# A change to a kernel

A Trainium2 kernel in raw Bass. Each change is traced through the code before it is run; then its result is given, and at the end why.

## The inputs

From the reference program:

~~~python
D_MODEL = 1024
BATCH = 1
SEQ = 512
DEPTH = 2
N_EVEN = (DEPTH + 1) // 2
N_ODD = DEPTH // 2
HEAD_DIM = 64
D_CONV_A = D_MODEL // 2
N_FOX_HEADS = (D_MODEL // 2) // HEAD_DIM
D_FOX = N_FOX_HEADS * HEAD_DIM
SHORT_CONV_WIDTH = 3
CONFORMER_CONV_WIDTH = 31
BLOCK_Q = 128
_FF_RAW = -(-8 * D_MODEL // 3)
D_FF = -(-_FF_RAW // 256) * 256
RMS_EPS = 1e-6
LN_EPS = 1e-5
OFF_GB = 0
OFF_GC = OFF_GB + D_CONV_A
OFF_XA = OFF_GC + D_CONV_A
OFF_Q = OFF_XA + D_CONV_A
OFF_K = OFF_Q + D_FOX
OFF_V = OFF_K + D_FOX
OFF_F = OFF_V + D_FOX
D_IN_EVEN = OFF_F + N_FOX_HEADS
N_A_LAYERS = DEPTH // 2
N_B_LAYERS = DEPTH - N_A_LAYERS
HG_EXPAND = 128
HG_HEADS = D_MODEL // HG_EXPAND
HG_DV = D_MODEL // HG_HEADS
HG_CHUNK = 32
ATT_HEAD_DIM = 64
ATT_Q_HEADS = D_MODEL // ATT_HEAD_DIM
ATT_KV_HEADS = 2
ATT_GROUP = ATT_Q_HEADS // ATT_KV_HEADS
WINDOW = 128
D_FF_2 = 2816
CONV_WIDTH = 3
EPS = 1e-6
F32 = jnp.float32
_drawn_inputs = setup_inputs
def setup_inputs(seed=0):
    out = dict(first_inputs(seed))
    for name, value in second_inputs(seed + 1).items():
        if name != "x":
            out[name + "_2"] = value
    return out
def setup_inputs(seed=0):
    import zlib
    import numpy as np
    out = dict(_drawn_inputs(seed))
    spreads = {}
    factors = {'b_pw1': 4.04,
     'ln_b': 4.315,
     'hg_norm_2': 6.962,
     'hg_lb_logits_2': 8.0,
     'hg_out_norm_2': 8.0,
     'kv_norm_2': 8.0,
     'attn_norm_2': 8.0,
     'attn_sinks_2': 8.0,
     'ffn_norm_2': 5.213,
     'ffn_conv_b_2': 8.0,
     'final_norm_2': 2.837}
    for name, (base, spread) in spreads.items():
        noise = np.random.default_rng([zlib.crc32(name.encode()), seed]).standard_normal(out[name].shape)
        drawn = base * np.exp(spread * noise) if base else spread * noise
        out[name] = __import__('jax').numpy.asarray(drawn.astype(out[name].dtype))
    for name, factor in factors.items():
        out[name] = (out[name] * factor).astype(out[name].dtype)
    return out
~~~

## The kernel

This version passes the check below. Parts that the changes do not touch are left out, as marked.

~~~python
from contextlib import ExitStack
import concourse.bass as bass
from concourse import mybir
F32 = mybir.dt.float32
F32R = mybir.dt.float32r
U32 = mybir.dt.uint32
ALU = mybir.AluOpType
ACT = mybir.ActivationFunctionType
AX_X = mybir.AxisListType.X
P = 128
T = 512
D = 1024
KC = D // P
TT = T // P
FF = 2816
FC = FF // P
FOX_HEADS, FOX_DIM = 8, 64
HG_HEADS = 8
SWA_HEADS, SWA_DIM, WINDOW = 16, 64, 128
SHORT_TAPS, LONG_TAPS, FFN_TAPS = 3, 31, 3
RMS_EPS, LN_EPS = 1e-6, 1e-5
LOW_ROW = 32
NEVER = -1e30
LEVELS = (1, 2, 4, 8, 16, 32, 64)
# ... lines 25 to 39 stand in the diff
    ("c_fq", 16), ("c_i", 8), ("c_g", 8), ("c_out", 8), ("c_ffn_in", 2 * FC), ("c_ffn_out", FC),
    ("d_kv", 2), ("d_q", 8), ("d_out", 8), ("d_ffn_in", 2 * FC), ("d_ffn_out", FC),
)
def starts(parts):
    at, out = 0, {}
    for name, n in parts:
        out[name] = at
        at += n
    return out, at
SLOT, N_SLOTS = starts(SLOT_PARTS)
VEC_PARTS = (
    ("mix_pre", 16), ("mix_post", 16), ("ffn_pre", 16), ("ffn_post", 16),
    ("w_forget", KC * FOX_HEADS), ("b_forget", 1), ("short_conv", SHORT_TAPS * 4),
    ("b_pw1", 16), ("w_dw", LONG_TAPS * KC), ("b_dw", KC), ("ln_g", KC), ("ln_b", KC), ("b_pw2", KC),
    ("hg_norm", KC), ("lb_logits", 2 * KC), ("hg_out_norm", 1), ("kv_norm", KC), ("attn_norm", KC),
    ("sinks", SWA_HEADS), ("ffn_norm_2", 2 * KC), ("ffn_conv_w", 2 * FFN_TAPS * FC), ("ffn_conv_b", 2 * FC),
    ("final_norm", KC),
)
# ... lines 58 to 65 stand in the diff
POST, _ = starts([(s, DVE_NORMS) for s in LATE[:4]])
SUM, _ = starts([(s, 1) for s in STATS])
USED, _ = starts([(s, KC) for s in DIRECT])
RS, _ = starts([(s, HG_HEADS if s == "c_head" else 1) for s in ORDER])
SPLITS = ("a_pre", "a_gate", "a_fpre", "b_pre", "b_ln", "b_fpre", "c_pre", "c_out", "c_fpre", "d_kv", "d_q", "d_fpre")
SPLIT, _ = starts([(s, 4 if s == "a_gate" else KC) for s in SPLITS])
VALUE, _ = starts([("a_gate", 4), ("b_ln", KC), ("c_out", KC)])
TOK, _ = starts([(s, 1) for s in ("a_pre", "c_pre")])
RESID, _ = starts([(s, KC) for s in ("a_mix", "a_ffn", "b_mix", "b_ffn", "c_mix", "c_ffn", "d_mix", "d_ffn")])
NORMED, _ = starts([(s, KC - DVE_NORMS) for s in ("a_mix", "a_ffn", "b_mix", "b_ffn")])
MADE, _ = starts([(s, KC) for s in ("a_mix", "a_ffn", "b_mix", "b_ffn")])
# ... lines 77 to 106 stand in the diff
            return where.enter_context(nc.sbuf_tensor(name, shape, dt))
        def sem(name):
            return ctx.enter_context(nc.semaphore(name))
        h = sb("h", [P, KC, T], F32)
        with ExitStack() as one:
            m = sb("m", [P, KC, T], F32, one)
        u_hi = sb("u_hi", [P, KC, T], F32R)
        u_lo = sb("u_lo", [P, KC, T], F32R)
        with ExitStack() as landing:
            raw = sb("raw", [P, RING, D], F32, landing)
        w_lo = sb("w_lo", [P, RING, D], F32R)
        w_hi = sb("w_hi", [P, RING, D], F32R)
        sq = sb("sq", [P, 2, T], F32)
        ut = sb("ut", [P, 2, T], F32)
        acc = sb("acc", [P, T], F32)
# ... lines 122 to 124 left out
        ident = identity[:, :]
        ones = sb("ones", [P, P], F32)
# ... lines 127 to 130 left out
        with ExitStack() as fox:
# ... lines 132 to 140 left out
            with ExitStack() as early:
# ... lines 142 to 147 left out
            ident_r = sb("ident_r", [P, P], F32R, fox)
            select = sb("select", [P, FOX_HEADS, P], F32R, fox)
# ... lines 150 to 169 stand in the diff
                cq = sb("cq", [P, HG_HEADS, T], F32, qk)
                ck = sb("ck", [P, HG_HEADS, T], F32, qk)
# ... lines 172 to 174 left out
            cv = sb("cv", [P, TT, D], F32, hgrn)
# ... lines 176 to 186 left out
            ds_ = sb("ds", [P, 2, TT, 2, 2 * WINDOW], F32, swa)
# ... lines 188 to 191 left out
        with ExitStack() as ffn:
# ... lines 193 to 195 left out
        bank = [ctx.enter_context(nc.psum_tensor(f"bank{i}", [P, T], F32)) for i in range(8)]
        STAT, TOK_STAT = bank[4], bank[5]
        raw_landed = [sem(f"raw_landed{j}") for j in range(RING)]
        hi_ready, w_ready, slot_done = sem("hi_ready"), sem("w_ready"), sem("slot_done")
        x_landed = [sem(f"x_landed{c}") for c in range(KC)]
# ... lines 201 to 208 stand in the diff
        made_ready, normed_0, normed, h_ready = (sem(n) for n in ("made_ready", "normed_0", "normed", "h_ready"))
        out_full = sem("out_full")
        gate_ready, ht_ready, hh_ready, hid_ready = sem("gate_ready"), sem("ht_ready"), sem("hh_ready"), sem("hid_ready")
        gconv0_ready, gconv_ready = sem("gconv0_ready"), sem("gconv_ready")
        scaled_out, y_ready, yp_ready, y_stored = (sem(n) for n in ("scaled_out", "y_ready", "yp_ready", "y_stored"))
        a_evac, f_full, f_read, f_exp, f_ln, logf, c_ready = (sem(n) for n in (
            "a_evac", "f_full", "f_read", "f_exp", "f_ln", "logf", "c_ready"))
        gc_evac, gc_ready, z_ready, sconv = sem("gc_evac"), sem("gc_ready"), sem("z_ready"), sem("sconv")
        qk_evac, qkh_ready, qkl_ready, f_evac, c_high, c_low, zeroed, rounded = (sem(n) for n in ("qk_evac", "qkh_ready", "qkl_ready", "f_evac", "c_high", "c_low", "zeroed", "rounded"))
        tok_full, tok_ln, tok_ready = sem("tok_full"), sem("tok_ln"), sem("tok_ready")
        scores_ready, max_ready, exp_ready, inv_ready, p_ready = (sem(n) for n in (
# ... lines 220 to 227 stand in the diff
            "level_full", "level_kept", "upd", "pv_part", "far_full", "far_kept", "co_full", "co_evac", "cg_mul"))
        d_kv_evac, d_vt_full, d_kv_ready, dk_low, d_q_evac, dq_high, dq_low = (sem(n) for n in (
            "d_kv_evac", "d_vt_full", "d_kv_ready", "dk_low", "d_q_evac", "dq_high", "dq_low"))
        ds_full, ds_ready, ds_max, ds_m, ds_nm, ds_exp, ds_sink, ds_den, ds_p = (sem(n) for n in (
            "ds_full", "ds_ready", "ds_max", "ds_m", "ds_nm", "ds_exp", "ds_sink", "ds_den", "ds_p"))
        dpt_full, dpt_ready, do_ready, doh_ready, dol_ready = (sem(n) for n in (
            "dpt_full", "dpt_ready", "do_ready", "doh_ready", "dol_ready"))
        def col(name, i=0, n=1):
            return vec[:, VEC[name] + i:VEC[name] + i + n]
        def window_bank(n, e):
            return bank[4 + 2 * e + n // 2][:, 2 * WINDOW * (n % 2):2 * WINDOW * (n % 2 + 1)]
        def rows_of(e):
            return slice(64 * e, 64 * e + 64)
        def window_small(c):
            at = 32 * (c % 2)
            return tuple(small[:, at + 8 * i:at + 8 * i + 8] for i in range(4))
        def pre_gain(split, c):
            name, at = {"a_pre": ("mix_pre", 0), "b_pre": ("mix_pre", KC), "c_pre": ("hg_norm", 0), "d_kv": ("kv_norm", 0),
                        "d_q": ("attn_norm", 0), "a_fpre": ("ffn_pre", 0), "b_fpre": ("ffn_pre", KC),
                        "c_fpre": ("ffn_norm_2", 0), "d_fpre": ("ffn_norm_2", KC)}[split]
            return col(name, at + c)
# ... lines 249 to 255 stand in the diff
        def ffn_full(eng, l, n):
            half, c = n // 4, n % 4
            if c < 3:
                eng.wait_ge(out_full, FULL[l] + 3 * half + c + 1)
            else:
                eng.wait_ge(slot_done, SLOT[f"{l}_ffn_out"] + HALF * (half + 1))
# ... lines 262 to 264 left out
        def _(sp):
            def load(s, j, n):
                sp.dma_start(raw[:, j, :], weights[n]).then_inc(raw_landed[j], 16)
            def load_x(c):
                sp.dma_start(h[:, c, :], x_t[:, c, :]).then_inc(x_landed[c], 16)
            sp.dma_start(vec[:, 0:KC], vectors[:, 0:KC]).then_inc(gain_landed, 16)
            load(0, 0, 0)
            load_x(0)
            load(1, 1, 1)
            for c in range(1, KC):
                load_x(c)
            load(2, 2, 2)
            sp.dma_start(vec[:, KC:], vectors[:, KC:]).then_inc(vec_landed, 16)
            load(3, 3, 3)
# ... lines 279 to 292 stand in the diff
                else:
                    sp.wait_ge(y_ready, DVE_LAST.index(c) + 1)
                sp.dma_start(out_t[:, c, :], m[:, c, :]).then_inc(y_stored, 16)
            sp.wait_ge(y_stored, 16 * KC)
        @block.gpsimd
        def _(pool):
            def low_part(s, j):
                pool.wait_ge(hi_ready, s + 1)
                pool.tensor_tensor(w_lo[:, j, :], raw[:, j, :], w_hi[:, j, :].bitcast(F32), ALU.subtract)\
                    .then_inc(w_ready, 1)
            def low_parts(a, b):
                if b - a >= RING:
                    with pool.Fori(0, (b - a) // RING) as i:
                        for n in range(RING):
                            low_part(RING * i + a + n, (a + n) % RING)
                for s in range(b - (b - a) % RING, b):
                    low_part(s, s % RING)
            def norm_output(stat):
                pool.wait_ge(rs_ready, RS[stat] + 1)
# ... lines 312 to 352 stand in the diff
            norm_output("b_fpost")
            low_parts(SLOT["c_fq"] + AHEAD - 1, N_SLOTS)
# ... lines 355 to 359 left out
        def _(pe):
            def product(out, wh, wl, xh, xl, start, stop):
                pe.matmul(out, wh, xh, start=start, stop=False)
                pe.matmul(out, wh, xl, start=False, stop=False)
                return pe.matmul(out, wl, xh, start=False, stop=stop)
            def weight(part, j, k, n=P):
                return part[:, j, k * n:(k + 1) * n]
            def chunk(s, i, out, xh, xl, ready=None, ks=range(KC)):
                j = s % RING
                pe.wait_ge(w_ready, s + RING * i + 1)
                for k in ks:
                    if ready:
                        ready(k)
                    last = product(out, weight(w_hi, j, k), weight(w_lo, j, k), xh[:, k, :], xl[:, k, :],
                                   k == 0, k == KC - 1)
                if ks[-1] == KC - 1:
                    last.then_inc(slot_done, 1)
            def two_chunks(s, outs, xh, xl, ready, ready_hi=None):
                pe.wait_ge(w_ready, s + 2)
                for k in range(KC):
# ... lines 380 to 389 left out
                    for e in range(2):
                        j = (s + e) % RING
                        last = product(outs[e][:, :], weight(w_hi, j, k), weight(w_lo, j, k), xh[:, k, :], xl[:, k, :],
# ... lines 393 to 395 left out
            def token_major(s, banks, first, final, free=None):
                j = s % RING
                pe.wait_ge(w_ready, s + 1)
                for t in range(TT):
                    if free:
                        free(t)
                    for k in range(2):
                        xs = slice(t * P, (t + 1) * P)
                        kk = 2 * first + k
                        last = product(banks[t][:, :], u_hi[:, kk, xs], u_lo[:, kk, xs],
# ... lines 406 to 408 left out
            def mean_square(name):
                if name in LATE:
                    pe.wait_ge(acc_ready, ACC[name] + KC - 2)
                    pe.matmul(STAT[:, :], ones[:, :], acc[:, :], start=True, stop=False)
                    pe.wait_ge(sq_ready, SQ[name] + KC)
                    pe.matmul(STAT[:, :], ones[:, :], sq[:, (KC - 1) % 2, :], start=False, stop=True).then_inc(sum_full, 1)
                else:
                    pe.wait_ge(acc_ready, ACC[name] + KC - 1)
                    pe.matmul(STAT[:, :], ones[:, :], acc[:, :], start=True, stop=True).then_inc(sum_full, 1)
                if name in TOK:
                    for t in range(TT):
                        last = pe.matmul(TOK_STAT[:, t:t + 1], acc[:, t * P:(t + 1) * P], ones[:, 0:1], start=True, stop=True)
                    last.then_inc(tok_full, 1)
# ... lines 422 to 521 left out
            def attend(hd, between):
                r = slice(64 * (hd % 2), 64 * (hd % 2) + 64)
                pe.wait_ge(p_ready, 4 * hd + 4)
                for kt in range(TT):
                    for qb in range(kt, TT):
                        last = pe.transpose(bank[4 + kt][:, qb * P:(qb + 1) * P], ap[:, qb, kt * P:(kt + 1) * P], ident)
# ... lines 528 to 531 left out
                for kt in range(TT):
                    pe.wait_ge(pt_ready, 4 * hd + kt + 1)
                    last = pe.matmul(bank[3][r, kt * P:T], av[:, kt, hd * FOX_DIM:(hd + 1) * FOX_DIM],
# ... lines 535 to 565 left out
            post_norm("a_post", SLOT["a_ffn_in"])
# ... lines 567 to 600 stand in the diff
            post_norm("b_fpost", SLOT["c_fq"])
            two_chunks(SLOT["c_fq"], bank[0:2], u_hi, u_lo, normed_input("c_pre"), high_input("c_pre"))
            for n in range(2, 16):
                if n >= 4:
                    pe.wait_ge(c_evac, n - 3)
                chunk(SLOT["c_fq"] + n, 0, bank[n % 4][:, :], u_hi, u_lo)
                if n == 2:
                    mean_square("c_pre")
# ... lines 609 to 634 left out
            for g in range(2):
                for lv in range(N_LEVEL):
# ... lines 637 to 639 left out
                    for e in range(4):
# ... lines 641 to 648 left out
                        for t in range(TT):
# ... lines 650 to 655 left out
                            last = pe.matmul(out, ck[:, hd, s], queries, start=True, stop=True)
# ... lines 657 to 788 left out
        def _(act):
            def log_table(n):
                act.activation(spare[:, n:n + 1], ones[:, 0:1], ACT.Ln)
# ... lines 792 to 799 left out
            def square(name, c, src, bias=0.0):
                if c >= 2:
                    if name in DIRECT:
                        act.wait_ge(sq_used, USED[name] + c - 1)
                    else:
                        act.wait_ge(acc_ready, ACC[name] + max(c - 2, 1))
                act.activation(sq[:, c % 2, :], src, ACT.Square, bias=bias).then_inc(sq_ready, 1)
            def root(name, i=0, src=STAT, scale=1.0 / D, e=0, to=rs):
                n = RS[name] + i
                if name in SUM:
                    act.wait_ge(sum_full, SUM[name] + 1)
                act.activation(to[:, :], src[:, :], ACT.Ln, bias=eps[:, e:e + 1], scale=scale).then_inc(rs_ln, 1)
                if name in TOK:
                    act.wait_ge(tok_full, TOK[name] + 1)
                    act.activation(rs_tok[:, :], TOK_STAT[:, 0:TT], ACT.Ln, bias=eps[:, e:e + 1], scale=scale).then_inc(tok_ln, 1)
                act.wait_ge(rs_ln, n + 1)
                act.activation(to[:, :], to[:, :], ACT.Exp, scale=-0.5).then_inc(rs_ready, 1)
                if name in TOK:
                    act.wait_ge(tok_ln, TOK[name] + 1)
                    act.activation(rs_tok[:, :], rs_tok[:, :], ACT.Exp, scale=-0.5).then_inc(tok_ready, 1)
# ... lines 820 to 923 left out
            for hd in range(FOX_HEADS):
# ... lines 925 to 937 left out
                for kt in range(TT):
                    act.wait_ge(pt_full, 4 * hd + kt + 1)
                    after(act, o_ready, hd)
                    act.activation(apt[:, kt, kt * P:T], bank[4 + kt][:, kt * P:T], ACT.Copy).then_inc(pt_ready, 1)
                conv_over(slots[-1])
                if hd % 2:
                    act.wait_ge(o_ready, hd + 1)
                    act.activation(acat_hi[:, 4 + hd // 2, :], bank[3][:, :], ACT.Copy).then_inc(oh_ready, 1)
            log_table(6)
# ... lines 947 to 949 left out
            feed_forward("a", None)
# ... lines 951 to 1011 stand in the diff
                act.wait_ge(u_ready, n - 1)
                for dst, done in ((by_hi[:, c, :], uh_ready), (ut[:, v % 2, :], ut_ready)):
                    act.activation(dst, by[:, c, :], ACT.Silu, bias=col("ln_b", c), scale=col("ln_g", c)).then_inc(done, 1)
            log_table(7)
            square_out("b_out", "b_post", lambda n: col("b_pw2", n))
# ... lines 1017 to 1026 left out
            for n in range(16):
# ... lines 1028 to 1031 left out
                if n % 2:
                    act.activation(cq[:, c, :], ut[:, c % 2, :], ACT.Sigmoid).then_inc(c_sig, 1)
# ... lines 1034 to 1049 left out
            def head_norm(hd):
                src = bank[2 + hd % 2] if hd < 4 else bank[hd]
# ... lines 1052 to 1159 left out
        def _(dve):
# ... lines 1161 to 1315 left out
            for hd in range(FOX_HEADS):
# ... lines 1317 to 1328 left out
                for n in range(hd * 12 // 8, (hd + 1) * 12 // 8):
# ... lines 1330 to 1336 left out
                    if kind == 1:
# ... lines 1338 to 1342 left out
                        for i, tap in enumerate((2, 1, 0)):
                            w = col("short_conv", tap * 4 + c)
                            if i == 0:
                                ins = dve.tensor_scalar(ay[:, :], az[:, tap:tap + T], w, None, ALU.mult)
                            else:
                                dve.wait_ge(sconv, 4 * c + i)
                                ins = dve.scalar_tensor_tensor(out=ay[:, :], in0=az[:, tap:tap + T], scalar=w,
                                                               in1=ay[:, :], op0=ALU.mult, op1=ALU.add)
                            ins.then_inc(sconv, 1)
# ... lines 1352 to 1357 left out
                if hd % 2:
                    c = 4 + hd // 2
                    dve.wait_ge(oh_ready, hd // 2 + 1)
                    dve.tensor_tensor(acat_lo[:, c, :], bank[3][:, :], acat_hi[:, c, :].bitcast(F32), ALU.subtract)\
                       .then_inc(ol_ready, 1)
            keep_out("a_out", "a_post")
            norm_add("a_mix", "mix_post", 0, "a_fpre", "a_fpre")
            feed_forward("a", None)
# ... lines 1366 to 1412 stand in the diff
            norm_add("b_mix", "mix_post", KC, "b_fpre", "b_fpre")
            feed_forward("b", None)
            keep_ffn("b", "b_fpost")
            norm_add("b_ffn", "ffn_post", KC, "c_pre", "c_pre")
            l0, l1, e0, e1 = col("lb_logits", 0, KC), col("lb_logits", KC, KC), small[:, 16:24], small[:, 24:32]
# ... lines 1418 to 1420 left out
            dve.tensor_tensor(e0, l0, top, ALU.subtract).then_inc(lb_step, 1)
            dve.tensor_tensor(e1, l1, top, ALU.subtract).then_inc(lb_step, 1)
            dve.wait_ge(lb_step, 4)
            dve.tensor_tensor(top, e0, e1, ALU.add).then_inc(lb_step, 1)
# ... lines 1425 to 1429 left out
            dve.tensor_scalar(rest, lb, -1.0, 1.0, ALU.mult, ALU.add).then_inc(lb_step, 1)
# ... lines 1431 to 1634 left out
    before = 0 if lv <= 1 else 4 + 12 * (lv - 2)
    return per_group * g + before + (e + 1 if lv == 1 else 3 * e + 2)
def kernel(**inputs):
# ... lines 1638 to 1663 left out
    weights = np.concatenate(slots)
# ... lines 1665 to 1670 left out
    vectors = np.concatenate([
        columns(a["norm_mix_pre"]), columns(a["norm_mix_post"]), columns(a["norm_ffn_pre"]), columns(a["norm_ffn_post"]),
        forget, b_forget, columns(a["w_short_conv"][0]), columns(a["b_pw1"]), columns(a["w_dw"][0]), columns(a["b_dw"]),
        columns(a["ln_g"]), columns(a["ln_b"]), columns(a["b_pw2"]), columns(a["hg_norm_2"]), columns(a["hg_lb_logits_2"]),
        columns(a["hg_out_norm_2"]), columns(a["kv_norm_2"]), columns(a["attn_norm_2"]),
        np.broadcast_to(a["attn_sinks_2"], (P, SWA_HEADS)), columns(a["ffn_norm_2"]), columns(a["ffn_conv_w_2"]),
# ... lines 1677 to 1680 left out
    squares = np.concatenate([np.eye(P), np.where(colm <= row, 0.0, NEVER),
                              np.where((far >= 0) & (far < WINDOW), far, -NEVER)], 1).astype(np.float32)
# ... lines 1683 to 1693 left out
    for name, v in arrays.items():
        arrays[name] = v = np.ascontiguousarray(v)
        args.append(nc.dram_tensor(f"{name}_dram", v.shape, mybir.dt.from_np(v.dtype), kind="ExternalInput").ap())
    args.append(nc.dram_tensor("out_dram", (P, KC, T), F32, kind="ExternalOutput").ap())
# ... lines 1698 to 1701 left out
~~~

## The check

Each version is built for the chip and then run in the instruction-level simulator with its race detector on. The run must end, and the outputs must be finite and agree with the reference within bounds. A version can fail by a data race, a semaphore race, a deadlock, NaN or inf, wrong values, a read of memory that it has not written, or a refusal by the build. The simulator fills memory that was never written with NaN and refuses most reads of bytes that still belong to an earlier tile. The race detector takes semaphore waits and drains, with what follows from them, as order. Queue order serves between TensorE's matmuls and transposes, except in the row-tile case below; on another engine it does not order a compute instruction's write after an earlier compute instruction's read, whatever the distance. It also counts as data races, when nothing orders them, two engines on one PSUM bank and 32-partition quadrant, reads included; two matmuls from different row tiles of one tiling mode into one bank and quadrant; and two Pool instructions in which different Q7 cores both read or both write the same 16 partitions, the cores being counted from each operand's start partition. A wait on an engine's compute instruction covers its earlier compute instructions. Most reads of SBUF or PSUM bytes last written under another tensor's name are refused, padding included.

## Change 1, to the kernel above

~~~diff
--- before.py
+++ after.py
@@ -25,15 +25,18 @@
 RING = 4
 AHEAD = 3
 HALF = FC // 2
-DVE_CHUNKS, POOL_CHUNK, PE_CHUNKS = (0, 2, 3, 4, 5), 1, (6, 7)
-SHARED, SHARED_FROM = 5, 23
-PROD_SLOT = 6
-PROD_TAPS = 2 * (2 * KC - PROD_SLOT)
+SHIFTS = 4
+GROUPS = P // 32
+STEPS = (LONG_TAPS + SHIFTS - 1) // SHIFTS
+REACH = T + SHIFTS * (STEPS - 1)
+PADDED = REACH + SHIFTS
+CONV_RING = 3
+CONV_LAG = 2
+LANDED = 16 * GROUPS * SHIFTS
 DVE_LAST, POOL_LAST = (0, 1, 3, 4, 6), (2, 5, 7)
 FIRST_TAPS = 3
 DVE_SLOTS = 2
 DVE_NORMS = 2
-CONV_ORDER = (0, 2, 3, 4, 6, 1, 7, 5)
 SLOT_PARTS = (
     ("a_q", 4), ("a_k", 4), ("a_v", 4), ("a_conv", 12), ("a_out", 8), ("a_ffn_in", 2 * FC), ("a_ffn_out", FC),
     ("b_in", 16), ("b_out", 8), ("b_ffn_in", 2 * FC), ("b_ffn_out", FC),
@@ -58,8 +61,8 @@
 VEC, N_VEC = starts(VEC_PARTS)
 STATS = ("a_pre", "a_post", "a_fpre", "a_fpost", "b_pre", "b_post", "b_fpre", "b_fpost",
          "c_pre", "c_fpre", "d_pre", "d_fpre", "final")
-DIRECT = ("b_var", "c_head")
-ORDER = STATS[:5] + ("b_var",) + STATS[5:9] + ("c_head",) + STATS[9:]
+DIRECT = ("c_head",)
+ORDER = STATS[:5] + ("b_var",) + STATS[5:9] + DIRECT + STATS[9:]
 SQ, _ = starts([(s, KC) for s in ORDER])
 LATE = ("a_post", "a_fpost", "b_post", "b_fpost", "final")
 ACC, _ = starts([(s, KC - 2 if s in LATE else KC - 1) for s in STATS])
@@ -77,30 +80,13 @@
 FULL, _ = starts([(s, 6) for s in "abcd"])
 HID, _ = starts([(s, FC) for s in "abcd"])
 CONVG, _ = starts([(s, 2 * FC) for s in "cd"])
-def tap_order():
-    items, done, made = [], {}, 0
-    left = {c: 0 for c in DVE_CHUNKS}
-    def taps(n):
-        for _ in range(n):
-            live = [c for c in DVE_CHUNKS if c < made and left[c] < (SHARED_FROM if c == SHARED else LONG_TAPS)][:2]
-            if live:
-                c = min(live, key=lambda c: done.get((c, left[c] - 1), 0))
-                items.append(("tap", c, left[c]))
-                done[c, left[c]] = len(done) + 1
-                left[c] += 1
-    for n in range(2 * KC):
-        per_slot = 0 if n < FIRST_TAPS else 6 + n % 2
-        items.append(("slot", n))
-        taps(min(per_slot, 2))
-        if n % 2:
-            items.append(("gated", n // 2))
-            made += 1
-        taps(per_slot - 2)
-    taps(KC * LONG_TAPS)
-    for c in PE_CHUNKS:
-        last, n = (("slot", 2 * c + 2), 2) if c < KC - 1 else (("gated", c), 12)
-        items.insert(items.index(last) + n, ("low", c))
-    return items, done
+def conformer_order():
+    items = []
+    for c in range(KC):
+        items += [("slot", 2 * c), ("slot", 2 * c + 1), ("gated", c)]
+        if c >= CONV_LAG:
+            items.append(("conv", c - CONV_LAG))
+    return items + [("conv", c) for c in range(KC - CONV_LAG, KC)]
 def build(nc, weights, vectors, squares, select_d, masks_d, x_t, out_t):
     with ExitStack() as ctx:
         def sb(name, shape, dt, where=ctx):
@@ -150,20 +136,19 @@
             acat_hi = sb("acat_hi", [P, KC, T], F32R, fox)
             acat_lo = sb("acat_lo", [P, KC, T], F32R, fox)
         with ExitStack() as conf:
-            bz = sb("bz", [P, KC, T + LONG_TAPS - 1], F32, conf)
-            ba = sb("ba", [P, 2, 2, T], F32, conf)
-            bz_hi = sb("bz_hi", [P, len(PE_CHUNKS), T + LONG_TAPS - 1], F32R, conf)
-            bz_lo = sb("bz_lo", [P, len(PE_CHUNKS), T + LONG_TAPS - 1], F32R, conf)
-            dg_hi = sb("dg_hi", [P, 4, P], F32R, conf)
-            dg_lo = sb("dg_lo", [P, 4, P], F32R, conf)
-            wt_hi = sb("wt_hi", [P, LONG_TAPS * KC], F32R, conf)
-            wt_lo = sb("wt_lo", [P, LONG_TAPS * KC], F32, conf)
             by = sb("by", [P, KC, T], F32, conf)
-            bprod = sb("bprod", [P, 2, T], F32, conf)
-            bown = sb("bown", [P, T], F32, conf)
-            bpart = sb("bpart", [P, T], F32, conf)
+            bshift = sb("bshift", [P, T], F32, conf)
+            bsum = sb("bsum", [P, T], F32, conf)
             bmean = sb("bmean", [P, T], F32, conf)
+            bvar = sb("bvar", [P, T], F32, conf)
             by_hi = sb("by_hi", [P, KC, T], F32R, conf)
+            with ExitStack() as gated:
+                bz = sb("bz", [P, CONV_RING, PADDED], F32, gated)
+                bz4 = sb("bz4", [P, CONV_RING, GROUPS, REACH], F32, gated)
+                bw = sb("bw", [P, CONV_RING, GROUPS * STEPS, 32], F32, gated)
+                bwv = sb("bwv", [P, GROUPS * STEPS, KC], F32, gated)
+                eye = sb("eye", [P, 32], F32, gated)
+                ba = sb("ba", [P, 2, 2, T], F32, gated)
             by_lo = sb("by_lo", [P, KC, T], F32R, conf)
         with ExitStack() as hgrn:
             with ExitStack() as qk:
@@ -201,8 +186,7 @@
         gain_landed, vec_landed, consts_landed, mask_landed, dist_landed = (sem(n) for n in (
             "gain_landed", "vec_landed", "consts_landed", "mask_landed", "dist_landed"))
         acc_ready, sum_full, scaled_ready, t2_ready = sem("acc_ready"), sem("sum_full"), sem("scaled_ready"), sem("t2_ready")
-        wf_ready, wt_ready, zh_ready, zl_ready, dg_ready, dg_used, tap_full, tap_evac = (sem(n) for n in (
-            "wf_ready", "wt_ready", "zh_ready", "zl_ready", "dg_ready", "dg_used", "tap_full", "tap_evac"))
+        wf_ready = sem("wf_ready")
         consts_made = sem("consts_made")
         sq_ready, sq_used, rs_ln, rs_ready = sem("sq_ready"), sem("sq_used"), sem("rs_ln"), sem("rs_ready")
         ut_ready, uh_ready, u_ready = sem("ut_ready"), sem("uh_ready"), sem("u_ready")
@@ -220,8 +204,12 @@
             "scores_ready", "max_ready", "exp_ready", "inv_ready", "p_ready"))
         pt_full, pt_ready, o_ready, oh_ready, ol_ready = (sem(n) for n in (
             "pt_full", "pt_ready", "o_ready", "oh_ready", "ol_ready"))
-        b_evac, b_sig, bz_ready, taps, pool_taps, pool_prod, prod_ready, shared_taps, mean_full, mean_ready, xc_ready, yn_ready = (sem(n) for n in (
-            "b_evac", "b_sig", "bz_ready", "taps", "pool_taps", "pool_prod", "prod_ready", "shared_taps", "mean_full", "mean_ready", "xc_ready", "yn_ready"))
+        b_evac, b_sig, bz_ready, taps_zeroed, taps_landed, bw_ready, conv_full, conv_made = (sem(n) for n in (
+            "b_evac", "b_sig", "bz_ready", "taps_zeroed", "taps_landed", "bw_ready", "conv_full", "conv_made"))
+        bz4_landed = [sem(f"bz4_landed{j}") for j in range(CONV_RING)]
+        shift_full, shift_ready, b_sums, b_squares, mean_full, mean_ready, msq_ready, var_full, var_ready, xc_ready, yn_ready = (
+            sem(n) for n in ("shift_full", "shift_ready", "b_sums", "b_squares", "mean_full", "mean_ready", "msq_ready",
+                             "var_full", "var_ready", "xc_ready", "yn_ready"))
         lb_step, c_evac, c_sig, c_qkf, i_evac, g_evac, g_ready = (sem(n) for n in (
             "lb_step", "c_evac", "c_sig", "c_qkf", "i_evac", "g_evac", "g_ready"))
         level_full, level_kept, upd, pv_part, far_full, far_kept, co_full, co_evac, cg_mul = (sem(n) for n in (
@@ -249,7 +237,7 @@
         wf = vec[:, VEC["w_forget"]:VEC["w_forget"] + KC * FOX_HEADS].rearrange("p (k n) -> p k n", k=KC)\
             .unsqueeze(2).to_broadcast([P, KC, P // FOX_HEADS, FOX_HEADS])
         select_raw = ap[:, 2:4, :].rearrange("p a (b n) -> p (a b) n", n=P)
-        TAP_ITEMS, TAP_DONE = tap_order()
+        B_ITEMS = conformer_order()
         def after(eng, s, n):
             if not (isinstance(n, int) and n <= 0):
                 eng.wait_ge(s, n)
@@ -279,14 +267,50 @@
             sp.dma_start(identity[:, :], squares[:, 0:P]).then_inc(consts_landed, 16)
             sp.dma_start(ap[:, 0, 0:P], squares[:, P:2 * P]).then_inc(consts_landed, 16)
             sp.dma_start(select_raw, select_d).then_inc(consts_landed, 16)
-            with sp.Fori(1, N_SLOTS // RING) as i:
-                for j in range(RING):
-                    sp.wait_ge(slot_done, RING * (i - 1) + j + 1)
-                    sp.dma_start(raw[:, j, :], weights[bass.ds(RING * i + j, 1)].rearrange("o p n -> p (o n)"))\
-                      .then_inc(raw_landed[j], 16)
+            def loads(a, b):
+                with sp.Fori(a // RING, b // RING) as i:
+                    for j in range(RING):
+                        sp.wait_ge(slot_done, RING * (i - 1) + j + 1)
+                        sp.dma_start(raw[:, j, :], weights[bass.ds(RING * i + j, 1)].rearrange("o p n -> p (o n)"))\
+                          .then_inc(raw_landed[j], 16)
+            def load_next(s):
+                sp.wait_ge(slot_done, s - RING + 1)
+                load(s, s % RING, s)
+            def load_taps():
+                sp.wait_ge(taps_zeroed, 1)
+                for i in range(SHIFTS):
+                    to = slice(32 * i, 32 * i + 32)
+                    sp.dma_start(eye[to, :], squares[0:32, 0:32]).then_inc(taps_landed, 16)
+                    for g in range(GROUPS):
+                        first = VEC["w_dw"] + i * KC
+                        steps = (LONG_TAPS - 1 - i) // SHIFTS + 1
+                        of = vectors[32 * g:32 * g + 32, VEC["w_dw"]:VEC["w_dw"] + LONG_TAPS * KC]\
+                            .rearrange("p (t c) -> p t c", c=KC)[:, i::SHIFTS, :]
+                        sp.dma_start(bwv[to, g * STEPS:g * STEPS + steps, :], of).then_inc(taps_landed, 16)
+            def shift_gated(c):
+                b = c % CONV_RING
+                sp.wait_ge(bz_ready, c + 1)
+                if c >= CONV_RING:
+                    sp.wait_ge(conv_full, GROUPS * (c - CONV_RING + 1))
+                for g in range(GROUPS):
+                    for i in range(SHIFTS):
+                        sp.dma_start(bz4[32 * i:32 * i + 32, b, g, :], bz[32 * g:32 * g + 32, b, i:i + REACH])\
+                          .then_inc(bz4_landed[b], 16)
+            first = SLOT["b_in"]
+            loads(RING, first - first % RING)
+            for s in range(first - first % RING, first + RING):
+                load_next(s)
+            load_taps()
+            for c in range(KC):
+                for s in (first + RING + 2 * c, first + RING + 2 * c + 1):
+                    load_next(s)
+                shift_gated(c)
+            last = first + RING + 2 * KC
+            for s in range(last, last + -last % RING):
+                load_next(s)
+            loads(last + -last % RING, N_SLOTS - N_SLOTS % RING)
             for n in range(N_SLOTS - N_SLOTS % RING, N_SLOTS):
-                sp.wait_ge(slot_done, n - RING + 1)
-                load(n, n % RING, n)
+                load_next(n)
             for c in range(KC):
                 if c in POOL_LAST:
                     sp.wait_ge(yp_ready, POOL_LAST.index(c) + 1)
@@ -312,41 +336,29 @@
                 pool.wait_ge(made_ready, MADE[f"{stat[0]}_{'ffn' if 'f' in stat else 'mix'}"] + KC)
                 for c in range(DVE_NORMS, KC):
                     pool.tensor_tensor(m[:, c, :], m[:, c, :], rs[:, :], ALU.mult).then_inc(normed, 1)
-            def add_product(tap):
-                c = POOL_CHUNK
-                pool.wait_ge(prod_ready, tap + 1)
-                after(pool, pool_taps, tap - 1)
-                pool.tensor_tensor(by[:, c, :], by[:, c, :], bprod[:, tap % 2, :], ALU.add).then_inc(pool_taps, 1)
-            own = []
-            def own_tap(c, tap, to, count, n):
-                w = col("w_dw", tap * KC + c).to_broadcast([P, T])
-                if n == 0:
-                    pool.wait_ge(bz_ready, c + 1)
-                    pool.tensor_tensor(to, bz[:, c, tap:tap + T], w, ALU.mult).then_inc(count, 1)
-                    return
-                pool.wait_ge(count, n)
-                pool.tensor_tensor(bown[:, :], bz[:, c, tap:tap + T], w, ALU.mult).then_inc(pool_prod, 1)
-                own.append(tap)
-                pool.wait_ge(pool_prod, len(own))
-                pool.tensor_tensor(to, to, bown[:, :], ALU.add).then_inc(count, 1)
+            def tap_blocks(c):
+                b = c % CONV_RING
+                if c >= CONV_RING:
+                    pool.wait_ge(conv_full, GROUPS * (c - CONV_RING + 1))
+                rows = bwv[:, :, c:c + 1].to_broadcast([P, GROUPS * STEPS, 32])
+                cols = eye[:, :].unsqueeze(1).to_broadcast([P, GROUPS * STEPS, 32])
+                pool.tensor_tensor(bw[:, b, :, :], rows, cols, ALU.mult).then_inc(bw_ready, 1)
             pool.wait_ge(w_ready, DVE_SLOTS)
             low_parts(DVE_SLOTS, SLOT["a_ffn_in"] + AHEAD - 1)
             norm_output("a_post")
             low_parts(SLOT["a_ffn_in"] + AHEAD - 1, SLOT["b_in"] + AHEAD - 1)
             norm_output("a_fpost")
             low_parts(SLOT["b_in"] + AHEAD - 1, SLOT["b_in"] + AHEAD)
+            pool.memset(bwv[:, :, :], 0.0).then_inc(taps_zeroed, 1)
             for n in range(2 * KC):
                 s = SLOT["b_in"] + AHEAD + n
                 low_part(s, s % RING)
-                if n >= PROD_SLOT:
-                    first = 2 * (n - PROD_SLOT) + 1
-                    add_product(first)
-                    add_product(first + 1)
-            for tap in range(PROD_TAPS + 1, LONG_TAPS):
-                own_tap(POOL_CHUNK, tap, by[:, POOL_CHUNK, :], pool_taps, tap - 1)
-            pool.wait_ge(pool_taps, LONG_TAPS - 1)
-            for n, tap in enumerate(range(SHARED_FROM, LONG_TAPS)):
-                own_tap(SHARED, tap, bpart[:, :], shared_taps, n)
+                if n == 1:
+                    pool.wait_ge(taps_landed, 16 * SHIFTS * (GROUPS + 1))
+                if 1 <= n <= CONV_RING:
+                    tap_blocks(n - 1)
+                if n % 2 and n // 2 >= CONV_RING:
+                    tap_blocks(n // 2)
             low_parts(SLOT["b_out"] + AHEAD, SLOT["b_ffn_in"] + AHEAD - 1)
             norm_output("b_post")
             low_parts(SLOT["b_ffn_in"] + AHEAD - 1, SLOT["c_fq"] + AHEAD - 1)
@@ -567,34 +579,42 @@
             feed_forward("a")
             post_norm("a_fpost", SLOT["b_in"])
             two_chunks(SLOT["b_in"], bank[0:2], u_hi, u_lo, normed_input("b_pre"), high_input("b_pre"))
-            for n in range(2, 16):
-                if n >= 4:
-                    pe.wait_ge(b_evac, n - 3)
-                chunk(SLOT["b_in"] + n, 0, bank[n % 4][:, :], u_hi, u_lo)
-                if n == 2:
-                    mean_square("b_pre")
-            for i, c in enumerate(PE_CHUNKS):
-                pe.wait_ge(zl_ready, i + 1)
-                for tap in range(LONG_TAPS):
-                    n = LONG_TAPS * i + tap
-                    pe.wait_ge(dg_ready, 2 * n + 2)
-                    product(bank[5 + i][:, :], dg_hi[:, n % 4, :], dg_lo[:, n % 4, :], bz_hi[:, i, tap:tap + T],
-                            bz_lo[:, i, tap:tap + T], tap == 0, tap == LONG_TAPS - 1).then_inc(dg_used, 1)
-            for n, c in enumerate(CONV_ORDER):
-                if c in PE_CHUNKS:
-                    pe.wait_ge(tap_evac, PE_CHUNKS.index(c) + 1)
-                elif c == POOL_CHUNK:
-                    pe.wait_ge(pool_taps, LONG_TAPS - 1)
-                elif c == SHARED:
-                    pe.wait_ge(taps, len(TAP_DONE) + 1)
-                else:
-                    pe.wait_ge(taps, TAP_DONE[c, LONG_TAPS - 1])
-                last = pe.matmul(STAT[:, :], ones[:, :], by[:, c, :], start=(n == 0), stop=(n == KC - 1))
-            last.then_inc(mean_full, 1)
-            pe.wait_ge(mean_ready, 1)
-            for c in range(KC):
-                pe.wait_ge(sq_ready, SQ["b_var"] + c + 1)
-                pe.matmul(STAT[:, :], ones[:, :], sq[:, c % 2, :], start=(c == 0), stop=(c == KC - 1)).then_inc(sq_used, 1)
+            def depthwise(c):
+                b = c % CONV_RING
+                out = bank[5 + b]
+                pe.wait_ge(bw_ready, c + 1)
+                pe.wait_ge(bz4_landed[b], LANDED * (c // CONV_RING + 1))
+                if c == CONV_RING:
+                    pe.wait_ge(conv_made, 1)
+                elif c > CONV_RING:
+                    pe.wait_ge(xc_ready, c - CONV_RING + 1)
+                for q in range(STEPS):
+                    for g in range(GROUPS):
+                        last = pe.matmul(out[32 * g:32 * g + 32, :], bw[:, b, g * STEPS + q, :],
+                                         bz4[:, b, g, SHIFTS * q:SHIFTS * q + T], start=(q == 0), stop=(q == STEPS - 1))
+                        if q == STEPS - 1:
+                            last.then_inc(conv_full, 1)
+            for what, n in B_ITEMS[2:]:
+                if what == "slot":
+                    if n >= 4:
+                        pe.wait_ge(b_evac, n - 3)
+                    chunk(SLOT["b_in"] + n, 0, bank[n % 4][:, :], u_hi, u_lo)
+                    if n == 2:
+                        mean_square("b_pre")
+                    if n == 2 * CONV_LAG + 3:
+                        pe.wait_ge(conv_made, 1)
+                        pe.matmul(STAT[:, :], ones[:, :], by[:, 0, :], start=True, stop=True).then_inc(shift_full, 1)
+                elif what == "conv":
+                    depthwise(n)
+            pe.wait_ge(shift_ready, 1)
+            pe.wait_ge(b_sums, KC - 2)
+            pe.matmul(STAT[:, :], ones[:, :], bsum[:, :], start=True, stop=False)
+            pe.wait_ge(b_squares, KC - 2)
+            pe.matmul(bank[7][:, :], ones[:, :], acc[:, :], start=True, stop=False)
+            pe.wait_ge(xc_ready, KC)
+            pe.matmul(STAT[:, :], ones[:, :], by[:, KC - 1, :], start=False, stop=True).then_inc(mean_full, 1)
+            pe.wait_ge(sq_ready, SQ["b_var"] + KC)
+            pe.matmul(bank[7][:, :], ones[:, :], sq[:, (KC - 1) % 2, :], start=False, stop=True).then_inc(var_full, 1)
             out_chunks("b_out", by_hi, by_lo, consumed("b_mix"), normed_input("b_ln"), high_input("b_ln"))
             post_norm("b_post", SLOT["b_ffn_in"])
             feed_forward("b")
@@ -951,61 +971,36 @@
             ffn_square_out("a", "a_fpost")
             scaled_input("b_pre", "a_ffn")
             square_h("b_pre", "a_ffn")
-            act.activation(wt_hi[:, :], col("w_dw", 0, LONG_TAPS * KC), ACT.Copy).then_inc(wt_ready, 1)
-            def high_gated(i):
-                act.wait_ge(bz_ready, PE_CHUNKS[i] + 1)
-                act.activation(bz_hi[:, i, :], bz[:, PE_CHUNKS[i], :], ACT.Copy).then_inc(zh_ready, 1)
-            def diagonal(i, tap):
-                n, at = LONG_TAPS * i + tap, tap * KC + PE_CHUNKS[i]
-                after(act, dg_used, n - 3)
-                act.activation(dg_hi[:, n % 4, :], ident, ACT.Identity, scale=col("w_dw", at)).then_inc(dg_ready, 1)
-                act.activation(dg_lo[:, n % 4, :], ident, ACT.Identity, scale=wt_lo[:, at:at + 1]).then_inc(dg_ready, 1)
             first_slots(SLOT["b_in"], "b_pre")
-            for n in range(16):
-                c = n // 2
-                if n >= 3:
+            def square_made(c):
+                act.wait_ge(xc_ready, c + 1)
+                if c >= 2:
+                    act.wait_ge(b_squares, max(c - 2, 1))
+                act.activation(sq[:, c % 2, :], by[:, c, :], ACT.Square).then_inc(sq_ready, 1)
+            for what, n in B_ITEMS:
+                if what == "slot" and n >= 3:
                     slot_over(SLOT["b_in"] + n)
-                if n % 2:
-                    act.wait_ge(b_evac, n + 1)
-                    act.activation(ba[:, c % 2, 1, :], ba[:, c % 2, 1, :], ACT.Sigmoid, bias=col("b_pw1", KC + c)).then_inc(b_sig, 1)
-                if n >= PROD_SLOT:
-                    for tap in range(0 if n == PROD_SLOT else 2 * (n - PROD_SLOT) + 1, 2 * (n - PROD_SLOT) + 3):
-                        at = tap * KC + POOL_CHUNK
-                        if tap == 0:
-                            act.wait_ge(bz_ready, POOL_CHUNK + 1)
-                            act.activation(by[:, POOL_CHUNK, :], bz[:, POOL_CHUNK, 0:T], ACT.Identity, scale=col("w_dw", at),
-                                           bias=col("b_dw", POOL_CHUNK)).then_inc(prod_ready, 1)
-                        else:
-                            after(act, pool_taps, tap - 2)
-                            act.activation(bprod[:, tap % 2, :], bz[:, POOL_CHUNK, tap:tap + T], ACT.Copy,
-                                           scale=col("w_dw", at)).then_inc(prod_ready, 1)
-                if n % 2 and c in PE_CHUNKS[:-1]:
-                    high_gated(PE_CHUNKS.index(c))
-                if n == 2 * KC - 2:
-                    act.wait_ge(wt_ready, 2)
-                    for tap in range(4):
-                        diagonal(0, tap)
-            def tap_over(i):
-                act.wait_ge(dg_used, LONG_TAPS * (i + 1))
-                act.activation(by[:, PE_CHUNKS[i], :], bank[5 + i][:, :], ACT.Identity, bias=col("b_dw", PE_CHUNKS[i]))\
-                   .then_inc(tap_evac, 1)
-            for i, c in enumerate(PE_CHUNKS):
-                for tap in range(0 if i else 4, LONG_TAPS):
-                    if tap == 6 and i == 0:
-                        high_gated(PE_CHUNKS.index(KC - 1))
-                    elif tap == 6:
-                        tap_over(i - 1)
-                    diagonal(i, tap)
-                if i == len(PE_CHUNKS) - 1:
-                    tap_over(i)
-            log_table(5)
+                    c = n // 2 - CONV_LAG - 1
+                    if n % 2 == 0 and c >= 1:
+                        square_made(c - 1)
+                elif what == "gated":
+                    act.wait_ge(b_evac, 2 * n + 2)
+                    act.activation(ba[:, n % 2, 1, :], ba[:, n % 2, 1, :], ACT.Sigmoid, bias=col("b_pw1", KC + n)).then_inc(b_sig, 1)
+                elif what == "conv" and n == 0:
+                    act.wait_ge(conv_full, GROUPS)
+                    act.activation(by[:, 0, :], bank[5][:, :], ACT.Identity, bias=col("b_dw", 0)).then_inc(conv_made, 1)
+                elif what == "conv" and n == 1:
+                    act.wait_ge(shift_full, 1)
+                    act.activation(bshift[:, :], STAT[:, :], ACT.Copy, scale=1.0 / P).then_inc(shift_ready, 1)
+            act.preload_act_table_set("natural_log_exp_and_others")
+            for c in range(KC - CONV_LAG - 2, KC):
+                square_made(c)
             act.wait_ge(mean_full, 1)
+            act.activation(bshift[:, :], STAT[:, :], ACT.Square, scale=1.0 / D).then_inc(msq_ready, 1)
             act.activation(bmean[:, :], STAT[:, :], ACT.Copy, scale=1.0 / D).then_inc(mean_ready, 1)
-            for c in range(KC):
-                act.wait_ge(xc_ready, c + 1)
-                square("b_var", c, by[:, c, :])
-            act.wait_ge(sq_used, USED["b_var"] + KC)
-            root("b_var", e=1)
+            act.wait_ge(var_ready, 1)
+            root("b_var", src=bvar, scale=1.0, e=1)
+            act.preload_act_table_set("silu_and_others")
             for c in range(KC):
                 n, v = SPLIT["b_ln"] + c, VALUE["b_ln"] + c
                 act.wait_ge(yn_ready, c + 1)
@@ -1366,47 +1361,66 @@
             keep_ffn("a", "a_fpost")
             norm_add("a_ffn", "ffn_post", 0, "b_pre", "b_pre")
             dve.memset(bz[:, :, 0:LONG_TAPS - 1], 0.0)
-            dve.wait_ge(wt_ready, 1)
-            dve.tensor_tensor(wt_lo[:, :], col("w_dw", 0, LONG_TAPS * KC), wt_hi[:, :].bitcast(F32), ALU.subtract)\
-               .then_inc(wt_ready, 1)
+            dve.memset(bz[:, :, LONG_TAPS - 1 + T:], 0.0)
             dve.wait_ge(rs_ready, RS["b_pre"] + 1)
-            for item in TAP_ITEMS:
-                c = item[1]
-                if item[0] == "slot":
-                    n = item[1]
+            def sums(c):
+                if c > 1:
+                    dve.wait_ge(b_sums, c - 1)
+                first = by[:, 0, :] if c == 1 else bsum[:, :]
+                dve.tensor_tensor(bsum[:, :], first, by[:, c, :], ALU.add).then_inc(b_sums, 1)
+            def squares_of(c):
+                dve.wait_ge(sq_ready, SQ["b_var"] + c + 1)
+                if c > 1:
+                    dve.wait_ge(b_squares, c - 1)
+                dve.tensor_tensor(acc[:, :], sq[:, 0, :] if c == 1 else acc[:, :], sq[:, c % 2, :], ALU.add).then_inc(b_squares, 1)
+            def shifted(c):
+                if c == 0:
+                    dve.wait_ge(shift_ready, 1)
+                    dve.tensor_tensor(by[:, 0, :], by[:, 0, :], bshift[:, :], ALU.subtract).then_inc(xc_ready, 1)
+                    return
+                dve.wait_ge(conv_full, GROUPS * (c + 1))
+                dve.scalar_tensor_tensor(out=by[:, c, :], in0=bank[5 + c % CONV_RING][:, :], scalar=col("b_dw", c),
+                                         in1=bshift[:, :], op0=ALU.add, op1=ALU.subtract).then_inc(xc_ready, 1)
+            for what, n in B_ITEMS:
+                if what == "slot":
                     dve.wait_ge(slot_done, SLOT["b_in"] + n + 1)
                     after(dve, bz_ready, n // 2 - 1)
                     dve.tensor_tensor(ba[:, n // 2 % 2, n % 2, :], bank[n % 4][:, :], rs[:, :], ALU.mult).then_inc(b_evac, 1)
-                elif item[0] == "gated":
-                    dve.wait_ge(b_evac, 2 * c + 1)
-                    dve.wait_ge(b_sig, c + 1)
-                    dve.scalar_tensor_tensor(out=bz[:, c, LONG_TAPS - 1:], in0=ba[:, c % 2, 0, :], scalar=col("b_pw1", c),
-                                             in1=ba[:, c % 2, 1, :], op0=ALU.add, op1=ALU.mult).then_inc(bz_ready, 1)
-                elif item[0] == "low":
-                    i = PE_CHUNKS.index(c)
-                    dve.wait_ge(zh_ready, i + 1)
-                    dve.tensor_tensor(bz_lo[:, i, :], bz[:, c, :], bz_hi[:, i, :].bitcast(F32), ALU.subtract).then_inc(zl_ready, 1)
-                else:
-                    tap = item[2]
-                    w = col("w_dw", tap * KC + c)
-                    if tap == 0:
-                        dve.wait_ge(bz_ready, c + 1)
-                        ins = dve.tensor_scalar(by[:, c, :], bz[:, c, 0:T], w, col("b_dw", c), ALU.mult, ALU.add)
-                    else:
-                        dve.wait_ge(taps, TAP_DONE[c, tap - 1])
-                        ins = dve.scalar_tensor_tensor(out=by[:, c, :], in0=bz[:, c, tap:tap + T], scalar=w, in1=by[:, c, :],
-                                                       op0=ALU.mult, op1=ALU.add)
-                    ins.then_inc(taps, 1)
-            dve.wait_ge(taps, len(TAP_DONE))
-            dve.wait_ge(shared_taps, LONG_TAPS - SHARED_FROM)
-            dve.tensor_tensor(by[:, SHARED, :], by[:, SHARED, :], bpart[:, :], ALU.add).then_inc(taps, 1)
+                elif what == "gated":
+                    if n >= CONV_RING:
+                        dve.wait_ge(bz4_landed[n % CONV_RING], LANDED * (n // CONV_RING))
+                    dve.wait_ge(b_evac, 2 * n + 1)
+                    dve.wait_ge(b_sig, n + 1)
+                    dve.scalar_tensor_tensor(out=bz[:, n % CONV_RING, LONG_TAPS - 1:LONG_TAPS - 1 + T], in0=ba[:, n % 2, 0, :],
+                                             scalar=col("b_pw1", n), in1=ba[:, n % 2, 1, :], op0=ALU.add, op1=ALU.mult)\
+                       .then_inc(bz_ready, 1)
+                elif n >= 1:
+                    if n == 1:
+                        shifted(0)
+                    shifted(n)
+                    dve.wait_ge(xc_ready, n)
+                    if n >= 2:
+                        sums(n - 1)
+                    if n >= 3:
+                        squares_of(n - 2)
+            squares_of(KC - 2)
+            dve.wait_ge(msq_ready, 1)
+            dve.wait_ge(var_full, 1)
+            dve.scalar_tensor_tensor(out=bvar[:, :], in0=bank[7][:, :], scalar=1.0 / D, in1=bshift[:, :],
+                                     op0=ALU.mult, op1=ALU.subtract).then_inc(var_ready, 1)
             dve.wait_ge(mean_ready, 1)
-            for c in range(KC):
+            def centred(c):
+                dve.wait_ge(xc_ready, c + 1)
                 dve.tensor_tensor(by[:, c, :], by[:, c, :], bmean[:, :], ALU.subtract).then_inc(xc_ready, 1)
+            centred(0)
+            centred(1)
             dve.wait_ge(rs_ready, RS["b_var"] + 1)
             for c in range(KC + 2):
                 if c < KC:
+                    dve.wait_ge(xc_ready, KC + c + 1)
                     dve.tensor_tensor(by[:, c, :], by[:, c, :], rs[:, :], ALU.mult).then_inc(yn_ready, 1)
+                if c + 2 < KC:
+                    centred(c + 2)
                 if c >= 2:
                     low_of("b_ln", c - 2, by_lo[:, c - 2, :], by_hi[:, c - 2, :])
             keep_out("b_out", "b_post", lambda n: col("b_pw2", n))
~~~

### Trace

1. Hunks in order.
- Constants: SHIFTS=4, GROUPS=4, STEPS=(31+3)//4=8, REACH=512+28=540, PADDED=544, LANDED=16*4*4=256, CONV_RING=3.
- ORDER keeps "b_var"; DIRECT drops it, so `USED["c_head"]` starts at 0.
- `conformer_order` replaces `tap_order`.
- Conf buffers: nested scope `gated` (bz, bz4, bw, bwv, eye, ba); by_lo is allocated after it closes.
- Semaphores: the tap group goes; shift, sum and landing ones come.
- SP: loads split around `load_taps` and `shift_gated`.
- Pool: memset of bwv, `tap_blocks`.
- PE: `depthwise` on banks 5 to 7, a shift matmul in STAT (bank 4), sums in STAT and bank 7.
- ACT: `square_made`, shift, mean, table preloads.
- DVE: gating into a ring of 3, `shifted`, `sums`, `squares_of`, `centred`.

2. Do the slot loads still cover every slot once? b_in = 32+44+22 = 98. `loads(4, 96)` gives 4..95; `load_next` 96..101; the c loop 102..117; last=118 and `-last % RING`=2 gives 118, 119. N_SLOTS=378, so `loads(120, 376)`, then 376 and 377. Every load of s waits slot_done s-3, as before.

3. Do the taps land correctly? Each i issues 1+4 DMAs: 20 × 16 = 320 = `16 * SHIFTS * (GROUPS + 1)`. `i::4` of 31 taps gives 8, 8, 8, 7, and `(30-i)//4+1` gives the same. Tap 31 keeps the memset zero. The DMAs wait `taps_zeroed`, so they follow the memset. eye is written on all 128 partitions, `32*i` for i=0..3.

4. Is the convolution right? bz4 partition 32i+p, group g, holds bz[32g+p, i+x]. bw there is the weight of tap i+4q, channel 32g+p, on the diagonal. The sum over i and q is w[i+4q]·bz[t+i+4q], which is the 31-tap form. The furthest DMA read is 3+540=543 ≤ 544; columns 0..29 and 542..543 are zeroed under the name bz, and 30..541 are written by the gate. No unwritten byte is read.

5. Is the matmul form legal? K=128, M=32, N=512 fp32 is one bank. Outputs start at 0, 32, 64, 96, which the Trainium skill's TensorEngine page lists as column tile positions. Each quadrant's `start=(q == 0)` clears bits only in the bank × quadrants written, per the PSUM page, so four interleaved groups in one bank are independent. Row tiles do not differ, as every operand has 128 rows.

6. Ring of bz and bz4. Gate n=3 waits `bz4_landed[0]` ≥ 256, n=6 ≥ 512: the earlier DMA reads are over. shift_gated(3) waits conv_full 4, shift_gated(7) waits 20 (conv 4): the earlier PE reads are over. PE conv 3 waits 512 on semaphore 0. Can increments of chunk 3 meet the wait for 256? They are issued only after conv 0, itself after that wait; DVE's gate 3 wait precedes bz_ready 4. Full counts are awaited throughout, so no partial count is trusted.

7. bw ring: `tap_blocks(3)` waits conv_full 4; the last, at n=15, waits 20. PE waits bw_ready c+1. Ordered both ways.

8. Banks 5 to 7. conv 3 waits conv_made 1 (ACT has read bank 5). conv 4 waits xc_ready 2, which is shifted(1), the reader of bank 6; conv 7 waits 5, which is shifted(4). DVE reads bank 5+n%3 after conv_full 4(n+1). Bank 7 was last conv 5's; `b_squares` 6 comes after shifted(7), so its reuse is ordered.

9. Can SP's in-order queue stall? load_taps waits a memset that needs only slot 100, already requested. Slots 102 and 103 are requested before shift_gated(0). Iteration c requests 102+2c and 103+2c on slots 2c and 2c+1 done, then waits bz_ready c+1. Slots 2c, 2c+1 were requested two iterations earlier. ACT's `slot_over` body is left out; if it prepares slot n+AHEAD, matching Pool's `SLOT["b_in"] + AHEAD + n`, then slot_over(b_in+3) needs slot 104, requested after bz_ready 1, whose sigmoid (`gated` 0) precedes it in ACT's list. In general slot 2c+6 needs gate c, which precedes slot 2c+3. No cycle in that reading.

10. Other waits round the engines. Pool at n=7 waits conv 0, which needs slots up to 5 (Pool n=2). At n=15 it waits conv 4, after slot 13 (Pool n=10), with bw_ready 5 from n=9. The shift: conv 0, ACT's conv_made, PE at n=7 writes STAT, ACT's shift_ready, DVE's shifted(0) at item conv 1. Each comes earlier in its own queue than what depends on it. PE slot n waits b_evac n-3, which DVE gives before the conv item that could hold it.

11. Squares. ACT makes 0, 1, 2, 3 at slots 8, 10, 12, 14, then 4..7. Square 2 waits b_squares 1 (squares_of(1), DVE conv 3, before slot 12). Square 4 waits 2, square 7 waits 5. squares_of(1) reads both halves; neither is rewritten before b_squares 1. DVE conv 7 does squares_of(5), then squares_of(6): six increments, as PE waits. sums(1..6) gives six too, and `wait_ge(xc_ready, n)` covers by[n-1].

12. Values. STAT sums chunks 0..6 via bsum plus chunk 7; bank 7 likewise. bvar = E[(y-s)²] − mean², with s a per-token shift, so it equals the variance; eps is added in `root` with `e=1`. by minus s minus bmean is the centred value. No cancellation beyond the shifted mean appears.

13. Is bshift overwritten early? ACT writes it after mean_full, which follows PE's wait on xc_ready 8, so the DVE readers are done. acc is next written after var_full. STAT's rewrite by the shift follows conv_made, a later ACT instruction than the `root` read of "b_pre". sq's next writes follow var_ready. Closed.

14. centred(c) raises xc_ready to 9+c; the multiply waits KC+c+1, so it sees its own chunk. centred(0) writes by[0] after var_full, which follows all square reads.

15. Overlays. by_lo (16384 bytes) covers bz (6528) and part of bz4. DVE writes it after conv_full 32, which PE reached after all the landings. The bwv memset lies where earlier scopes lived; Pool first passes `rs_ready` of a_fpost and `made_ready`, which follow the last feed-forward product. Reads of by_lo are of its own writes.

16. Space. New conf: 40960 + 6528 + 25920 + 12288 + 1024 + 128 + 8192 = 95040 bytes. Old: 17344 + 8192 + 8672 + 4096 + 1984 + 16384 + 4096 + 3·2048 + 32768 = 99680. It shrinks.

17. Operand rules. DVE takes one PSUM input each time; Pool touches SBUF only, from partition 0. `act.preload_act_table_set` is not defined in the printed lines; the Trainium skill does not name the call, so a builder refusal stays a residual risk.

18. No fault was found. The riskiest access is the reuse of bz4 and banks 5 to 7 by the later convs, closed by `sp.wait_ge(conv_full, GROUPS * (c - CONV_RING + 1))`, by `pe.wait_ge(conv_made, 1)` for conv 3 and by `pe.wait_ge(xc_ready, c - CONV_RING + 1)` after it. The residue is the unseen `slot_over` and the builder. The forecast is that the version passes.

Verdict before the run: it passes the check (chance of passing: 77 in 100).

### Result

The version passed the check. It also gave the right result on a Trainium2 chip.

## Why change 1 passed

A near version deadlocked:

~~~text
DeadlockException: Deadlock detected!
simulate(): machine quiescent with 12 timeline(s) still parked — deadlock:
  Core 0: ACT waits for PE, PE waits for ACT.
  The program has branches, so an instruction said to be still to come may never run.
  Core 0: ACT is stuck at I-9885 (Activation, kernel.py:831): sq_used (Sem127) is 1 and must be >= 9. PE I-5493 (Matmult, kernel.py:652) would add 1, but comes 1 instruction after I-5492, where PE is stuck; 6 more instructions would add to it.
[cut]
~~~

From that version to this one:

~~~diff
--- before.py
+++ after.py
@@ -62,6 +62,6 @@
 STATS = ("a_pre", "a_post", "a_fpre", "a_fpost", "b_pre", "b_post", "b_fpre", "b_fpost",
          "c_pre", "c_fpre", "d_pre", "d_fpre", "final")
-DIRECT = ("b_var", "c_head")
-ORDER = STATS[:5] + ("b_var",) + STATS[5:9] + ("c_head",) + STATS[9:]
+DIRECT = ("c_head",)
+ORDER = STATS[:5] + ("b_var",) + STATS[5:9] + DIRECT + STATS[9:]
 SQ, _ = starts([(s, KC) for s in ORDER])
 LATE = ("a_post", "a_fpost", "b_post", "b_fpost", "final")
~~~

The place where the near version broke was the `sq_used` count. The old kernel raised it eight times for `b_var`, by the removed matmul ending `.then_inc(sq_used, 1)`. The new path squares through `square_made`, which waits on `b_squares`, and none of the new conformer matmuls raises `sq_used`. `USED` is built from `DIRECT`, so `DIRECT = ("c_head",)` puts `USED["c_head"]` at 0.

In `square`, the line `act.wait_ge(sq_used, USED[name] + c - 1)` then asks for 1 at c=2.

The near version kept `"b_var"` in `DIRECT`, so `USED["c_head"]` was 8 and c=2 would have asked for 9. Its message fits: ACT I-9885 needs `sq_used` at least 9 and it is 1. PE I-5493 and six more would bring it to 8 in all, so 9 cannot be met by them. PE is parked one instruction before, at I-5492, and the message says only that it waits for ACT. The blocked ACT instruction, at kernel.py:831, is the `ACT.Ln` activation in `root`, not the square at c=2; what PE waits for is not shown in the printed lines. The old kernel asked for the same 9, but eight `b_var` increments stood behind it. `ORDER` keeps `b_var` in its place, so `SQ` and `RS` do not move.

The rule comes from the code and the message: a semaphore base must equal the increments really issued before it.

The trace in hindsight. Step 1 decided it with "DIRECT drops it, so `USED["c_head"]` starts at 0", but no later step set that base against the removed increments. Step 11 follows `b_squares` and leaves `sq_used` out, and step 18 names another riskiest place. The recounts hold: 378 slots, 320 tap increments, 95040 against 99680 bytes.

Step 9 rested on the left-out `slot_over` and step 15 partly on left-out buffers. The pass settles the doubts of steps 9 and 17 for this build: no deadlock, and `preload_act_table_set` was accepted. The chip run gave the right result too.

To carry over. When a change takes one stage off a shared counting semaphore, check that the table of bases drops that stage as well, and recompute the first wait of the next stage that uses it.
